# A change to a kernel

A Trainium2 kernel in raw Bass. Each change is traced through the code before it is run; then its result is given, and at the end why.

## The inputs

From the reference program:

~~~python
D_MODEL = 1024
BATCH = 1
SEQ = 512
DEPTH = 1
DEC_BATCH = 8
DEC_SEQ = 1
PAST_LEN = 1024
PAGE_SIZE = 128
HEAD_DIM = 64
POOL_WINDOWS = (2, 4, 8, 16)
POOL_WIDTH = D_MODEL // 4
POOL_GROUP = POOL_WIDTH // len(POOL_WINDOWS)
POOL_STATE = max(POOL_WINDOWS) - 1
NSA_WIDTH = D_MODEL // 2
NSA_HEADS = NSA_WIDTH // HEAD_DIM
NSA_KV_HEADS = 2
NSA_REP = NSA_HEADS // NSA_KV_HEADS
N_BRANCH = 3
CMP_BLOCK = 32
CMP_STRIDE = 16
CMP_HIDDEN = 2 * HEAD_DIM
SEL_BLOCK = 64
SEL_TOPK = 16
CMP_PER_SEL = SEL_BLOCK // CMP_STRIDE
WINDOW = 512
FORCE_BONUS = 1000.0
MEM_LEN = 256
MEM_WIDTH = D_MODEL - POOL_WIDTH - NSA_WIDTH
MEM_HEADS = 4
MEM_HEAD_DIM = MEM_WIDTH // MEM_HEADS
ROPE_DIM = HEAD_DIM // 4
ROPE_THETA = 500000.0
N_EXPERT_GROUPS = 4
EXPERTS_PER_GROUP = 8
TOP_K_INNER = 2
EXPERT_FF = 512
Q_BLOCK = 128
N_KV_SLOTS = 4
NSA_KV_WIDTH = N_BRANCH * 2 * NSA_KV_HEADS * HEAD_DIM
GATE_WIDTH = NSA_HEADS * N_BRANCH
EPS = 1e-6
~~~

The reference program's inputs, by name, type and shape:

~~~text
x_prompt: float32 [1, 512, 1024]
x_sample: float32 [8, 1, 1024]
cache_kv: float32 [1, 80, 128, 4, 2, 64]
cache_win: float32 [1, 8, 512, 2, 2, 64]
state_pool: float32 [1, 8, 15, 256]
cache_mem_kv: float32 [1, 8, 256, 2, 4, 64]
page_table: int32 [8, 8]
mem_prompt: float32 [1, 256, 1024]
g_attn: float32 [1, 1024]
w_in: float32 [1, 1024, 1816]
g_q: float32 [1, 64]
g_k: float32 [1, 3, 64]
pe_cmp: float32 [1, 2, 32, 64]
w_cmp1: float32 [1, 2, 2048, 128]
w_cmp2: float32 [1, 2, 128, 64]
w_pool: float32 [1, 4, 64, 64]
s_pool: float32 [1, 256]
g_mem: float32 [1, 1024]
w_mem_kv: float32 [1, 1024, 512]
g_mq: float32 [1, 64]
g_mk: float32 [1, 64]
g_mix: float32 [1, 1024]
w_out: float32 [1, 1024, 1024]
g_ffn: float32 [1, 1024]
w_router1: float32 [1, 1024, 4]
b_router1: float32 [1, 4]
w_router2: float32 [1, 1024, 4, 8]
b_router2: float32 [1, 4, 8]
w_gate: float32 [1, 4, 8, 1024, 512]
w_up: float32 [1, 4, 8, 1024, 512]
w_down: float32 [1, 4, 8, 512, 1024]
~~~

## The kernel

This version passes the check below. Parts that the changes do not touch are left out, as marked.

~~~python
from contextlib import ExitStack
import concourse.bass as bass
from concourse import mybir
F32 = mybir.dt.float32
BF16 = mybir.dt.bfloat16
I32 = mybir.dt.int32
U32 = mybir.dt.uint32
ALU = mybir.AluOpType
ACT = mybir.ActivationFunctionType
AX = mybir.AxisListType
P = 128
D = 1024
KD = D // P
T = 512
NB = 8
PAST = 1024
PAGE = 128
HD = 64
R, G = 4, 2
# ... lines 20 to 27 left out
TILES = T // P
ROWS = [P] * TILES + [NB]
NC_P = T // 16 - 1
NC_S = PAST // 16 - 1
NSEQ = NB + 1
N_ITEMS = 2 + TILES + 1
ORDER = [0, 1, NB] + list(range(2, NB))
HALVES = [(s, hf) for s in ORDER for hf in range(2 if s < NB else 1)]
KP = ORDER.index(NB)
U0, Q0, K0, M0, V0, G0 = 0, 256, 768, 1152, 1408, 1792
ZW = 1816
ZC = ZW // 4
NG = (V0 - Q0) // HD
# ... lines 41 to 44 left out
CAP = 64
NTOK = T + NB
# ... lines 47 to 49 left out
UNIT = KD * FF
# ... lines 51 to 71 left out
C_LAST = C_HALF + 1
# ... lines 73 to 79 stand in the diff
C_PST = C_BAND + 12 * P
C_PDG = C_PST + 4 * NB
BW = C_PDG + 4 * NB
def constants():
# ... lines 84 to 93 left out
    for t in range(5):
        pos = (t * P + i if t < TILES else np.full(P, PAST)).astype(np.float32)
# ... lines 96 to 99 left out
    for w, win in enumerate(WINDOWS):
# ... lines 101 to 103 left out
        before = ((tout + P - tin < win) & (tout + P - tin > 0)) / np.float32(win)
# ... lines 105 to 126 left out
    turn, at = rank // 16, rank % 16
# ... lines 128 to 136 left out
        self.eng, self.sem, self.n = eng, sem, 0
    def then(self, ins):
        self.n += 1
        ins.then_inc(self.sem, 1)
        self.eng.wait_ge(self.sem, self.n)
class Kernel:
    def __init__(self, nc, ins, outs):
        self.nc, self.ins, self.outs = nc, ins, outs
# ... lines 145 to 160 left out
    def c(self, at, n, rows=P):
        return self.consts[0:rows, at:at + n]
    def front_parts(self, sizes):
        parts, at = [], 0
# ... lines 165 to 189 left out
        at = 6 * ZW + D + n_items * NG + 2 * KD
# ... lines 191 to 193 left out
        S = lambda n: self.sem(n, st)
        ident_in, consts_in, gains_in, head_in = S("ident_in"), S("consts_in"), S("gains_in"), S("head_in")
        win_in, wmem_in = [S(f"win_in{j}") for j in range(4)], [S(f"wmem_in{j}") for j in range(2)]
        x_in = [S(f"x_in{j}") for j in range(len(xin))]
# ... lines 198 to 200 left out
        ms_ready, rms_ready, sq_ready, gms_ready, grms_ready, z_done, stored = (S(n) for n in (
            "ms_ready", "rms_ready", "sq_ready", "gms_ready", "grms_ready", "z_done", "stored"))
# ... lines 203 to 207 left out
        xs = [I["mem"][j * P:(j + 1) * P, :] for j in range(2)] + [I["x"][t * P:t * P + ROWS[t], :] for t in tile_of[first:]]
# ... lines 209 to 351 left out
            def root(t):
                act.wait_ge(ms_ready, t + 1)
                nc.scalar.activation(stat[0:rows[t], t, 2:3], stat[0:rows[t], t, 1:2], ACT.Sqrt).then_inc(rms_ready, 1)
# ... lines 355 to 475 left out
        S = lambda n: self.sem(n, st)
# ... lines 477 to 479 left out
        xk, KsT, KwT, KmT, gxk, _, xv, gxv, _, Q, Qm, w2, w2pad, imp, scb, sst, kTn, gat, g64, hbias, zb, _, winK, memK = self.front_parts(
            (3072, 1024, 512, 512, NG3, 182, 3072, NG3, 290, NB * 72, 2 * NB * 36, 128, 256, 96, 64, 16, 16, 24, 3, 2, 256, 35, 1024, 1024))
# ... lines 482 to 506 left out
        ps, z = self.ps, self.z
        sel0, win0, misc, hid, cmp_ = ps[:, 0:2, :], ps[:, 2, :], ps[:, 3, :], ps[:, 6, :], ps[:, 7, :]
        kcT, vc = self.kcT, self.vc
        smp = TILES
        units = {s: 8 if s < NB else 2 for s in ORDER}
# ... lines 512 to 537 left out
            def out(s):
                for u in range(1, units[s], 2):
                    dve.wait_ge(turned, first[s] + u + 1)
                    if u < 4:
                        dst = XT[u % 2][:, slot_of[s], :, :, 32 * (u // 2):32 * (u // 2) + 32]
                        src = ps[:, 5, :].rearrange("p (g m r) -> p g r m", g=G, r=8)
                    else:
                        dst = KsT[:, 512:1024] if u == 5 else KmT[:, :, :].rearrange("p a n -> p (a n)")
                        src = ps[:, 5, :]
                    nc.vector.tensor_copy(dst, src).then_inc(out_d, 1)
# ... lines 548 to 587 left out
            def peak(j, rows, src, mark):
                ch.then(nc.vector.tensor_reduce(sst[0:rows, j, 0:1], src, AX.X, ALU.max))
                ch.then(nc.vector.tensor_scalar(sst[0:rows, j, 1:2], sst[0:rows, j, 0:1], -SCALE, None, ALU.mult))
                marks[mark] = ch.n
# ... lines 592 to 728 left out
            def out(s):
                for u in range(0, units[s], 2):
                    act.wait_ge(turned, first[s] + u + 1)
                    if u < 4:
                        dst = XT[u % 2][:, slot_of[s], :, :, 32 * (u // 2):32 * (u // 2) + 32]
                        src = ps[:, 4, :].rearrange("p (g m r) -> p g r m", g=G, r=8)
                    else:
                        dst, src = KsT[:, 0:512] if u == 4 else KwT[:, :], ps[:, 4, :]
                    nc.scalar.copy(dst, src).then_inc(out_a, 1)
                if s + 2 < NB:
                    act.wait_ge(turned, first[s] + 8)
                    self.load_new_keys(act, s + 2)
# ... lines 741 to 833 left out
            def score(s, part):
                q = Q[:, 64 * s:64 * s + 64]
                if part == 0:
                    if s == 0:
                        pe.wait_ge(q_ready, 1)
                    pe.wait_ge(out_a, (first[s] + 8) // 2)
                    pe.wait_ge(out_d, (first[s] + 8) // 2)
                    nc.tensor.matmul(sel0[0:64, 0, :], q, KsT[:, 0:512], **add)
                    nc.tensor.matmul(win0[64:128, :], q, KwT[:, :], **add)
                elif part == 1:
                    nc.tensor.matmul(sel0[0:64, 1, :], q, KsT[:, 512:1024], **add)
                elif part == 2:
                    for a in range(2):
                        nc.tensor.matmul(misc[64:96, 128:384], Qm[:, a, 32 * s:32 * s + 32], KmT[:, a, :], **add)
                else:
                    for a in range(2):
                        ins = nc.tensor.matmul(misc[0:64, 64 + a:65 + a], q, kTn[:, a, s:s + 1], **add)
                    ins.then_inc(scored, 1)
# ... lines 852 to 983 left out
        (area, mT, mz, mkT, rms, state, w_pool, cols, w_router, gate, stt, sq, xin) = self.front_parts(
            (4 * D, KD * NTOK, 1024, 512, 256, 256, 128, 10, KD * 36, TILES * 24, 6 * 32, 8, 2 * D))
        self.area, self.late_room = area, mT
        self.mT = mT.rearrange("p (k n) -> p k n", k=KD)
# ... lines 988 to 991 left out
        self.state, self.cols = state, cols
# ... lines 993 to 997 left out
        self.w_out, self.rows_g, self.bands = w[:, 0:8192].rearrange("p (k n) -> p k n", k=KD), w[:, 8192:8192 + ROW], w[:, 8192 + ROW:8192 + ROW + BW]
        self.sqT = w[:, 8192 + ROW + BW:8192 + ROW + BW + D].rearrange("p (k n) -> p k n", k=KD)
        self.bands_in, self.mix_consts_in, self.cols_in, self.wout_in = (self.sem(n, self.stack) for n in ("bands_in", "mix_consts_in", "cols_in", "wout_in"))
        self.x4_in = [self.sem(f"x4_in{j}", self.stack) for j in range(TILES + 1)]
        self.rows4 = [self.xin4[:, 0, :], self.xin4[:, 1, :], self.xg[:, 0, :], self.xg[:, 1, :], self.bands[:, 0:D]]
    def kept(self):
        keep, NT = self.spare[:, HALF:], TILES + 1
        one, total, rank, pw, row = (keep[:, sum(KEEP[:j]):sum(KEEP[:j + 1])] for j in range(5))
        return one.rearrange("p (t k e) -> p t k e", t=NT, k=2), total, rank, pw.rearrange("p (t k) -> p t k", t=NT), row
    def load_mix(self, sp):
# ... lines 1008 to 1013 left out
        for i in range(2):
            sp.dma_start(self.rows4[i], I["x"][OUT_ORDER[i] * P:OUT_ORDER[i] * P + P, :]).then_inc(self.x4_in[i], 16)
        sp.dma_start(self.rows_g, I["mix_rows"][D:].partition_broadcast(P)).then_inc(self.wout_in, 16)
        for j in range(2):
            sp.dma_start(self.w_out[:, 4 * j:4 * j + 4, :], I["w_out"].rearrange("(k p) n -> p k n", k=KD)[:, 4 * j:4 * j + 4, :]).then_inc(self.wout_in, 16)
        sp.dma_start(self.w_router, I["w_router"].rearrange("(p k) n -> p k n", k=KD)).then_inc(self.wout_in, 16)
    def attend(self):
        nc, I, O = self.nc, self.ins, self.outs
        st = ExitStack()
        S = lambda n: self.sem(n, st)
        ps, z = self.ps, self.z
# ... lines 1025 to 1027 left out
        mT, mz, mkT, gate, stt, rms, cols, sqT = self.mT, self.mz, self.mkT, self.gate, self.stt, self.rms, self.cols, self.sqT
        probS = self.w_a[:, 0:8192].rearrange("p (b j n) -> p b j n", b=2, j=2)
        probM = self.w_a[:, 8192:10240].rearrange("p (b j n) -> p b j n", b=2, j=2)
        probC = self.w_a[:, 10240:10752].rearrange("p (b j n) -> p b j n", b=2, j=2)
        rT = self.w_a[:, 10752:10752 + 2 * NTOK].rearrange("p (a n) -> p a n", a=2)
        pT = self.xg.rearrange("p u (j n) -> p u j n", j=2)
        bands, state, w_pool = self.bands, self.state, self.w_pool
        rows_p = self.w_a[:, 7680:8192]
        spare = self.w_a[:, 10752 + 2 * NTOK:]
        rms_of = [spare[:, 0:96], rms, state.rearrange("p (j n) -> p j n", j=2), spare[:, 96:352].rearrange("p (j n) -> p j n", j=2), rms]
        ident, ones = self.c(C_ID, P), self.c(C_ONE, P)
        (mz_in, gclamp, gexp, steps, turned, out_a, out_d) = (S(n) for n in (
            "mz_in", "gate_clamped", "gate_exp", "attend_dve", "qk_turned", "qk_out_a", "qk_out_d"))
        (scores, peaks, exps, factors, weighed, weighed_d, p_turned, p_turned_d, pT_a, pT_d, valued, o_out) = (S(n) for n in (
# ... lines 1042 to 1049 stand in the diff
        for a in range(2):
# ... lines 1051 to 1053 left out
        pre.append(([mz[:, j, 128 * a:128 * a + 128] for a in range(2) for j in range(2)], mkT[:, :, :].rearrange("p a n -> p (a n)")))
# ... lines 1055 to 1080 stand in the diff
        def view(a, u):
            n, w, s = shape(u)
            return a[:, :, 0:n * s].rearrange("p j (n s) -> p j n s", n=n)[:, :, :, 0:w]
        def prob(u):
            t, kind, rs = units[u]
            n, w, s = shape(u)
            if kind == "cmp":
                return view(probC[:, t % 2, :, :], u)
# ... lines 1089 to 1094 stand in the diff
                sp.dma_start(mz[:, j, :], O["mem_p"][j * P:(j + 1) * P, :]).then_inc(mz_in, 16)
# ... lines 1096 to 1117 stand in the diff
                    pe.wait_ge(mz_in, 32)
# ... lines 1119 to 1123 left out
            def score(u):
                t, kind, rs = units[u]
# ... lines 1126 to 1130 left out
                if kind == "cmp":
                    for r in range(R):
                        for g in range(G):
                            hs = slice(64 * g, 64 * g + 64)
                            ins = nc.tensor.matmul(ps[:, b + g, 32 * r:32 * r + NC_P], qT[hs, r, q], self.kcT[hs, KP, 0:NC_P], start=True, stop=True)
                            last[g] = ins
                elif kind == "mem":
                    for h in range(MH):
                        hs = slice(64 * (h % 2), 64 * (h % 2) + 64)
# ... lines 1140 to 1142 left out
                else:
                    w = (t + 1) * P
                    for i, r in enumerate(rs):
                        for g in range(G):
                            hs = slice(64 * g, 64 * g + 64)
                            ins = nc.tensor.matmul(ps[:, b + g, w * i:w * i + w], qT[hs, r, q], kT[hs, int(kind == "win"), 0:w], start=True, stop=True)
# ... lines 1149 to 1151 left out
            def turn(v):
                t, kind, k = values[v]
                w = (t + 1) * P
                for j in (1, 0):
# ... lines 1156 to 1164 left out
                            ins = nc.tensor.transpose(ps[:, 4 + j, 128 * c:128 * c + 128], probS[:, int(kind == "win"), j, w * c + 128 * k:w * c + 128 * k + 128], ident)
                    ins.then_inc(p_turned_d if j else p_turned, 1)
            def value(v):
                t, kind, k = values[v]
# ... lines 1169 to 1185 stand in the diff
                        ins = nc.tensor.matmul(ps[hs, 6, :], self.vc[0:NC_P, KP, hs], pT[0:NC_P, v % 2, j, :], start=True, stop=False, skip_group_check=True)
                    elif kind == "mem":
                        for hp in range(2):
                            h = 2 * hp + j
                            for m in range(2):
                                c = 128 * (2 * hp + m)
                                ins = nc.tensor.matmul(ps[hs, 7, 128 * hp:128 * hp + 128], mz[:, m, 256 + 64 * h:320 + 64 * h], pT[:, v % 2, j, c:c + 128],
# ... lines 1193 to 1200 stand in the diff
                for w in range(4):
                    rows = slice(64 * (w % 2), 64 * (w % 2) + 64)
# ... lines 1203 to 1218 left out
            def pool_ssq():
                pe.wait_ge(y_squared, 2)
# ... lines 1221 to 1226 stand in the diff
                    out = ps[64 * (w % 2):64 * (w % 2) + 64, 7, half + NB * (w // 2):half + NB * (w // 2) + NB]
                    nc.tensor.matmul(out, state[0:n, 64 * w:64 * w + 64], bands[0:n, C_PST + NB * w:C_PST + NB * w + NB], start=True, stop=False, skip_group_check=True)
                    nc.tensor.matmul(out, z[0:NB, TILES, U0 + 64 * w:U0 + 64 * w + 64], bands[0:NB, C_PDG + NB * w:C_PDG + NB * w + NB], start=False, stop=True, skip_group_check=True)
                for c in range(6):
                    ins = nc.tensor.transpose(ps[:, 7, half + 32 + NB * c:half + 32 + NB * c + NB], self.o_s[:, P * c:P * c + P], self.consts[0:NB, C_ID:C_ID + NB])
                ins.then_inc(s_in_psum, 1)
            def sample_y():
                pe.wait_ge(rs_out, 1)
                for a in range(2):
                    for b in range(2):
                        rows = slice(64 * b, 64 * b + 64)
# ... lines 1238 to 1246 stand in the diff
                            ins = nc.tensor.matmul(ps[:, 7, half + 96 + NB * i:half + 96 + NB * i + NB], ones, sqT[:, k, 0:NB], start=(k == k0), stop=(k == k1 - 1), skip_group_check=True)
                else:
                    for i, (k0, k1) in enumerate(((2, 6), (6, 8))):
                        for k in range(k0, k1):
                            ins = nc.tensor.matmul(ps[:, 7, half + P * i:half + P * i + P], ones, sqT[:, k, :], start=(k == k0), stop=(k == k1 - 1), skip_group_check=True)
                ins.then_inc(ssq_in_psum, 1)
            pe.wait_ge(out_a, PRE_A)
            pe.wait_ge(out_d, PRE_D)
# ... lines 1255 to 1262 stand in the diff
                    for u in issued(v):
# ... lines 1264 to 1278 stand in the diff
            for n in range(1, len(pre), 2):
# ... lines 1280 to 1288 left out
            def peak(u):
                t, kind = units[u][0:2]
# ... lines 1291 to 1316 left out
            def factor(u):
# ... lines 1318 to 1329 left out
                if kind == "mem":
                    nc.vector.reciprocal(f, total).then_inc(factors, 1)
# ... lines 1332 to 1340 left out
                else:
                    nc.vector.tensor_tensor(pr, pr, f[:, n:2 * n].unsqueeze(2).broadcast_to([P, n, w]), ALU.mult).then_inc(weighed_d, 1)
# ... lines 1343 to 1363 stand in the diff
                else:
# ... lines 1365 to 1378 stand in the diff
                dve.wait_ge(p_turned_d, v + 1)
                if v >= 2:
                    dve.wait_ge(valued, v - 1)
                nc.vector.tensor_copy(pT[0:rows, v % 2, 1, :], ps[0:rows, 5, :]).then_inc(pT_d, 1)
            peak(0)
            peak(1)
# ... lines 1385 to 1413 stand in the diff
            for n in range(0, len(pre), 2):
                act.wait_ge(turned, n + 1)
                nc.scalar.activation(pre[n][1], ps[:, 4, :], ACT.Copy, scale=-SCALE if n in queries else 1.0).then_inc(out_a, 1)
            def exp(u):
                t, kind = units[u][0:2]
                b = 2 * (u % 2)
                act.wait_ge(peaks, u + 1)
                if u in before_u:
                    act.wait_ge(p_turned, before_u[u] + 1)
                pr, sc = prob(u), view(ps[:, b:b + 2, :], u)
                if kind == "cmp":
                    for j in range(2):
                        ins = nc.scalar.activation(pr[:, j, :, :], pr[:, j, :, :], ACT.Exp, scale=-1.0)
                else:
                    n = shape(u)[0]
                    for i in range(2 * n):
                        ins = nc.scalar.activation(pr[:, i // n, i % n, :], sc[:, i // n, i % n, :], ACT.Exp, bias=stt[:, u % 6, 0, i:i + 1],
                                                   scale=-1.0, accum_out=stt[:, u % 6, 2, i:i + 1])
                ins.then_inc(exps, 1)
            def weigh(u):
                n = shape(u)[0]
                act.wait_ge(factors, u + 1)
                pr = prob(u)[:, 0, :, :]
                for i in range(n):
                    ins = nc.scalar.activation(pr[:, i, :], pr[:, i, :], ACT.Copy, scale=stt[:, u % 6, 3, i:i + 1])
                ins.then_inc(weighed, 1)
            def take(v):
                kind = values[v][1]
                rows = NC_P if kind == "cmp" else P
                act.wait_ge(p_turned, v + 1)
# ... lines 1444 to 1466 stand in the diff
                    exp(u)
# ... lines 1468 to 1488 stand in the diff
        st = ExitStack()
        S = lambda n: self.sem(n, st)
        ps = self.ps
# ... lines 1492 to 1498 stand in the diff
        spread = self.sqT.rearrange("p k n -> p (k n)")
        room, at = self.front[:, 4 * D + KD * NTOK:], 0
# ... lines 1501 to 1504 left out
        prod, hot_tok, hot_w = (a.rearrange("p (t k e) -> p t k e", t=NT, k=2) for a in (prod, hot_tok, hot_w))
# ... lines 1506 to 1512 stand in the diff
        (steps, cleared, h_in_psum, hms, hroot, hn_ready, hT_in_psum, hT_ready, l_in_psum,
# ... lines 1514 to 1516 left out
        def sync(sp):
            sp.wait_ge(valued, NV)
            for i in range(2, NT):
                t = OUT_ORDER[i]
                sp.dma_start(xin[i][0:ROWS[t], :], I["x"][t * P:t * P + ROWS[t], :]).then_inc(x_in[i], 16)
            between = [(6, 7), (0, 1), (2,), (10,), (3,)]
# ... lines 1523 to 1529 stand in the diff
                    sp.wait_ge(h_in_psum, hcount[i])
# ... lines 1531 to 1543 left out
        def gpsimd(pool):
            pool.wait_ge(valued, NV)
# ... lines 1546 to 1553 left out
        def tensor(pe, last_ssq):
            ident = lambda n: self.consts[0:n, C_ID:C_ID + n]
# ... lines 1556 to 1566 stand in the diff
                        for k in range(KD):
                            ins = nc.tensor.matmul(ps[0:r, b + a, :], m[:, k, :], w_out[:, k, 512 * a:512 * a + 512], start=(k == 0), stop=(k == KD - 1))
                    ins.then_inc(h_in_psum, 1)
                else:
                    for k in range(KD):
                        for a in range(4):
                            ins = nc.tensor.matmul(ps[32 * a:32 * a + r, b, 0:256], m[:, k, :], w_out[:, k, 256 * a:256 * a + 256], start=(k == 0), stop=(k == KD - 1))
                            if k == KD - 1:
                                ins.then_inc(h_in_psum, 1)
            def turn_hn(i):
                r = ROWS[OUT_ORDER[i]]
                if i < NT - 1:
                    pe.wait_ge(hn_ready, i + 1)
                else:
                    pe.wait_ge(hg_ready, 1)
                if i >= 1:
                    pe.wait_ge(hT_ready, i)
                for k in range(KD):
                    ins = nc.tensor.transpose(ps[:, 4 + k // 4, 128 * (k % 4):128 * (k % 4) + r], hn[0:r, i % 2, k:D:KD], ident(r))
                ins.then_inc(hT_in_psum, 1)
            def router(i):
                r = ROWS[OUT_ORDER[i]]
                pe.wait_ge(hT_ready, i + 1)
                if i >= 2:
                    pe.wait_ge(l_out, i - 1)
                for k in range(KD):
                    ins = nc.tensor.matmul(ps[0:r, 6 + i % 2, 0:36], hT[:, i % 2, k, 0:r], w_router[:, k, :], start=(k == 0), stop=(k == KD - 1))
                ins.then_inc(l_in_psum, 1)
# ... lines 1595 to 1614 stand in the diff
# ... lines 1615 to 1635 left out
        def scalar(act):
# ... lines 1637 to 1642 left out
            for i, t in enumerate(OUT_ORDER):
                r = ROWS[t]
                if t == TILES:
                    act.wait_ge(h_in_psum, hcount[i])
# ... lines 1647 to 1653 left out
# ... lines 1654 to 1660 stand in the diff
# ... lines 1661 to 1668 left out
# ... lines 1669 to 1685 stand in the diff
                ch.then(nc.vector.reciprocal(sq[0:r, 3:4], sq[0:r, 1:2]))
                nc.vector.scalar_tensor_tensor(hn[0:r, i % 2, :], h[i][0:r, :], sq[0:r, 3:4], gf[0:r, :], ALU.mult, ALU.mult).then_inc(hn_ready, 1)
            def weigh_last():
                i, rows = NT - 1, hn[:, (NT - 1) % 2, :]
                dve.wait_ge(x_in[i], 16)
                dve.wait_ge(stored[i % 2], 32 * (i // 2))
                for a in range(2):
                    half = slice(512 * a, 512 * a + 512)
                    dve.wait_ge(h_in_psum, hcount[i] - 1 + a)
# ... lines 1695 to 1705 left out
            def logits(i):
                t = OUT_ORDER[i]
                dve.wait_ge(l_in_psum, i + 1)
                if i == NT - 1:
# ... lines 1710 to 1721 stand in the diff
            logits(NT - 1)
# ... lines 1723 to 1809 left out
    def load_unit(self, sp, u, parts=(0, 1)):
# ... lines 1811 to 1823 left out
    def experts(self):
        nc, I, O = self.nc, self.ins, self.outs
        st = ExitStack()
        S = lambda n: self.sem(n, st)
        ps, xg, xg_in, unit_in = self.ps, self.xg, self.xg_in, self.unit_in
        FH = FF // 2
        _, _, xT, gc, hh, yb = self.front_parts((UNIT, UNIT, 4 * KD * CAP, 2 * FH, 2 * FH, D))
# ... lines 1831 to 1846 left out
        NT = TILES + 1
# ... lines 1848 to 2112 left out
            self.w_a = sb("w_a", [P, 3 * KD * FF])
# ... lines 2114 to 2120 left out
            self.ps = self.stack.enter_context(nc.psum_tensor("ps", [P, 8, 512], F32))
# ... lines 2122 to 2192 left out
    ins = {k: nc.dram_tensor(f"in_{k}", v.shape, mybir.dt.from_np(v.dtype), kind="ExternalInput").ap() for k, v in arrays.items()}
# ... lines 2194 to 2202 left out
~~~

## The check

Each version is built for the chip and then run in the instruction-level simulator with its race detector on. The run must end, and the outputs must be finite and agree with the reference within bounds. A version can fail by a data race, a semaphore race, a deadlock, NaN or inf, wrong values, a read of memory that it has not written, or a refusal by the build. The simulator fills memory that was never written with NaN and refuses most reads of bytes that still belong to an earlier tile.

## Change 1, to the kernel above

~~~diff
--- before.py
+++ after.py
@@ -73,7 +73,8 @@
 C_SLOT = C_LAST + 1
 CW = C_SLOT + CAP
 FAR = 2048
-OUT_ORDER = [0, 1, TILES, 2, 3]
+TURN = [3, 2, 1, 0]
+OUT_ORDER = TURN[0:2] + [TILES] + TURN[2:]
 ROUTE = [(TILES + 1) * n for n in (36, 72, NEXP, 2 * NEXP, 2 * NEXP, 2 * NEXP, 2 * CAP)]
 KEEP = [2 * (TILES + 1) * NEXP, NEXP, 2 * (TILES + 1), 2 * (TILES + 1), NEXP]
 C_BAND = 0
@@ -1042,8 +1043,8 @@
             "scores", "peaks", "exps", "factors", "weighed", "weighed_d", "p_turned", "p_turned_d", "pT_a", "pT_d", "valued", "o_out"))
         (r_in_psum, rT_a, rT_d, y_in_psum, y_out, y_squared, s_in_psum, os_out, rs_out, ys_in_psum, ys_out) = (S(n) for n in (
             "r_in_psum", "rT_a", "rT_d", "y_in_psum", "y_out", "y_squared", "s_in_psum", "os_out", "rs_out", "ys_in_psum", "ys_out"))
-        (squared, ssq_in_psum, ms_ready, root_ready, normed) = (S(n) for n in (
-            "squared", "ssq_in_psum", "ms_ready", "root_ready", "normed"))
+        (squared, ssq_in_psum, ms_ready, root_ready, inverted, scaled, normed, piece_in_psum, piece_out, gained) = (S(n) for n in (
+            "squared", "ssq_in_psum", "ms_ready", "root_ready", "inverted", "scaled", "normed", "piece_in_psum", "piece_out", "gained"))
         pre = []
         for r in range(R):
             pre.append(([z[:, t, Q0 + 128 * r:Q0 + 128 * r + 128] for t in range(TILES)], qT[:, r, :]))
@@ -1055,26 +1056,45 @@
         queries = (0, 1, 2, 3, 6, 7)
         PRE_A, PRE_D = (len(pre) + 1) // 2, len(pre) // 2
         fit = [4, 2, 1, 1]
-        units = [(t, kind, rs) for t in range(TILES)
+        units = [(t, kind, rs) for t in TURN
                  for kind, rs in [("cmp", range(R))] + [("sel", range(r, r + fit[t])) for r in range(0, R, fit[t])]
                  + [("mem", range(R))] + [("win", range(r, r + fit[t])) for r in range(0, R, fit[t])]]
         NU = len(units)
-        values = [(t, kind, k) for t in range(TILES) for kind in ("cmp", "sel", "mem", "win") for k in range(t + 1 if kind in ("sel", "win") else 1)]
+        values = [(t, kind, k) for t in TURN for kind in ("cmp", "sel", "mem", "win") for k in range(t + 1 if kind in ("sel", "win") else 1)]
         NV = len(values)
         need = [max(u for u in range(NU) if units[u][0:2] == values[v][0:2]) for v in range(NV)]
         last_of = {values[v][0:2]: v for v in range(NV)}
-        end_of = [last_of[t, "win"] for t in range(TILES)]
+        end_of = [last_of[t, "win"] for t in TURN]
+        pos = [TURN.index(t) for t in range(TILES)]
         ahead = []
-        for t in range(TILES):
-            base, n, more, k = units.index((t, "cmp", range(R))), R // fit[t], R // fit[t + 1] + 1 if t + 1 < TILES else 0, t + 2
+        for p, t in enumerate(TURN):
+            base, n, more, k = units.index((t, "cmp", range(R))), R // fit[t], R // fit[TURN[p + 1]] + 1 if p + 1 < TILES else 0, t + 2
             ahead += [base + n + 1 - ((n + 1) * -p // k) for p in range(k)]
             ahead += [base + 2 * n + 2 - (more * -p // k) for p in range(k)]
         ahead.append(NU)
-        self.attend_sems = (valued, p_turned, o_out, normed, NV)
+        self.attend_sems = (valued, p_turned, o_out, scaled, normed, NV)
         issued = lambda v: range(ahead[v], ahead[v + 1])
-        before_u = {u: last_of[(t - (1 if kind in ("sel", "win") else 2), kind)] for u, (t, kind, _) in enumerate(units) if t >= (1 if kind in ("sel", "win") else 2)}
-        after_end = lambda n, v, tiles=range(TILES - 1): [t for t in tiles if end_of[t] + n == v]
+        back = lambda kind: 1 if kind in ("sel", "win") else 2
+        before_u = {u: last_of[(TURN[pos[t] - back(kind)], kind)] for u, (t, kind, _) in enumerate(units) if pos[t] >= back(kind)}
         half = 256
+        misc_at = {"ssq1": 12, "turn": 13, "y": 14, (0, 0): 16, (0, 1): 17, "ssq0": 18, (0, 2): 19, "ssq2": 20, (0, 3): 21,
+                   (1, 0): 24, (1, 1): 25, "ssq3": 26, (1, 2): 27, (1, 3): 28}
+        misc = list(misc_at)
+        misc_before = lambda v: sum(at < v for at in misc_at.values())
+        misc_in = lambda v: [m for m in misc if misc_at[m] == v]
+        ended = lambda v: sum(e < v for e in end_of)
+        squares = (1, 0, 2, 3, 4)
+        pieces = [m for m in misc if m not in ("turn", "y", "ssq0", "ssq1", "ssq2", "ssq3")]
+        def misc_read(eng, n):
+            use = misc[n - 1] if n else None
+            if use == "turn":
+                eng.wait_ge(os_out, 1)
+            elif use == "y":
+                eng.wait_ge(ys_out, 1)
+            elif use in pieces:
+                eng.wait_ge(piece_out, pieces.index(use) + 1)
+            elif use:
+                eng.wait_ge(ms_ready, squares.index(int(use[3])) + 2)
         def shape(u):
             t, kind, rs = units[u]
             return {"cmp": (4, NC_P, 32), "mem": (2, MEM, MEM)}.get(kind, (len(rs), (t + 1) * P, (t + 1) * P))
@@ -1089,6 +1109,13 @@
             if kind == "mem":
                 return view(probM[:, t % 2, :, :], u)
             return probS[:, int(kind == "win"), :, rs[0] * w:(rs[0] + n) * w].rearrange("p j (n s) -> p j n s", n=n)
+        def scaling(a, k):
+            if a == 0:
+                i = 0 if k < 2 else 1 if k < 6 else 2
+                return mT[:, k, T:NTOK], rms_of[0][:, 32 * i:32 * i + NB]
+            t = TURN[a - 1]
+            q = slice(t * P, t * P + P)
+            return mT[:, k, q], rows_p[:, q] if k < 2 else rms_of[a][:, 0 if k < 6 else 1, :]
         def sync(sp):
             sp.dma_start(self.bands, I["bands"]).then_inc(self.bands_in, 16)
             for j in range(2):
@@ -1096,22 +1123,38 @@
             self.load_mix(sp)
         def gpsimd(pool):
             def square(a):
-                pool.wait_ge(ssq_in_psum, a + 1)
+                pool.wait_ge(ssq_in_psum, squares.index(a) + 1)
                 if a == 0:
                     pool.wait_ge(os_out, 1)
                     pool.wait_ge(ys_out, 1)
                     nc.gpsimd.tensor_tensor(sqT[:, :, 0:NB], mT[:, :, T:NTOK], mT[:, :, T:NTOK], ALU.mult).then_inc(squared, 1)
                 else:
-                    t = a - 1
-                    pool.wait_ge(o_out, t + 1)
+                    t = TURN[a - 1]
+                    pool.wait_ge(o_out, a)
                     m = mT[:, 2:KD, t * P:t * P + P]
                     nc.gpsimd.tensor_tensor(sqT[:, 2:KD, :], m, m, ALU.mult).then_inc(squared, 1)
-            for v in range(NV):
-                if v == 5:
-                    square(0)
-                for t in after_end(2, v):
-                    square(t + 1)
-            square(TILES)
+            def scale(a, n):
+                pool.wait_ge(self.cols_in, 32)
+                q = slice(T, NTOK) if a == 0 else slice(TURN[a - 1] * P, TURN[a - 1] * P + P)
+                w = NB if a == 0 else P
+                m = mT[:, :, q]
+                nc.gpsimd.tensor_tensor(m, m, cols[:, 0:KD].unsqueeze(2).broadcast_to([P, KD, w]), ALU.mult).then_inc(gained, 1)
+                pool.wait_ge(inverted, n)
+                pool.wait_ge(gained, n)
+                for k0, k1 in ((0, 2), (2, 6), (6, 8)):
+                    by = scaling(a, k0)[1].unsqueeze(1).broadcast_to([P, k1 - k0, w])
+                    ins = nc.gpsimd.tensor_tensor(m[:, k0:k1, :], m[:, k0:k1, :], by, ALU.mult)
+                ins.then_inc(scaled, 1)
+            square(1)
+            pool.wait_ge(squared, 1)
+            scale(1, 1)
+            square(0)
+            square(2)
+            pool.wait_ge(squared, 3)
+            scale(0, 2)
+            scale(2, 3)
+            square(3)
+            square(4)
         def tensor(pe):
             for n, (srcs, _) in enumerate(pre):
                 if n == len(pre) - 1:
@@ -1169,17 +1212,13 @@
                 pe.wait_ge(pT_a, v + 1)
                 pe.wait_ge(pT_d, v + 1)
                 if kind == "cmp":
-                    if t == 0:
+                    if pos[t] == 0:
                         pe.wait_ge(ms_ready, 1)
                         pe.wait_ge(y_squared, 2)
                     else:
-                        pe.wait_ge(o_out, t)
+                        pe.wait_ge(o_out, pos[t])
                 if kind == "mem":
-                    if t == 0:
-                        pe.wait_ge(rs_out, 1)
-                        pe.wait_ge(os_out, 1)
-                    else:
-                        pe.wait_ge(ms_ready, t + 2)
+                    misc_read(pe, misc_before(v + 1))
                 for j in range(2):
                     hs = slice(64 * j, 64 * j + 64)
                     if kind == "cmp":
@@ -1193,8 +1232,12 @@
                                                        start=(m == 0), stop=(m == 1), skip_group_check=True)
                     else:
                         V = V0 + 128 * (1 if kind == "sel" else 2) + 64 * j
-                        ins = nc.tensor.matmul(ps[hs, 6, :], z[:, k, V:V + 64], pT[:, v % 2, j, :], start=False, stop=(v == end_of[t]), skip_group_check=True)
+                        ins = nc.tensor.matmul(ps[hs, 6, :], z[:, k, V:V + 64], pT[:, v % 2, j, :], start=False, stop=(v in end_of), skip_group_check=True)
                 ins.then_inc(valued, 1)
+            def misc_free(use):
+                misc_read(pe, misc.index(use))
+                if ended(misc_at[use]):
+                    pe.wait_ge(o_out, ended(misc_at[use]))
             def windows():
                 pe.wait_ge(self.bands_in, 16)
                 band = lambda w, j, n=P: bands[:, C_BAND + (3 * w + j) * P:C_BAND + (3 * w + j) * P + n]
@@ -1221,6 +1264,14 @@
                 for a in range(2):
                     ins = nc.tensor.matmul(ps[:, 6, :], ones, sqT[:, 4 * a:4 * a + 4, :].rearrange("p k n -> p (k n)"), start=(a == 0), stop=(a == 1))
                 ins.then_inc(ssq_in_psum, 1)
+            def piece(i, c):
+                t = OUT_ORDER[i]
+                if i == 0:
+                    pe.wait_ge(self.wout_in, 64)
+                pe.wait_ge(scaled, 2 * i + 1)
+                for k in range(KD):
+                    ins = nc.tensor.matmul(ps[:, 7, half:2 * half], mT[:, k, t * P:t * P + P], self.w_out[:, k, half * c:half * c + half], start=(k == 0), stop=(k == KD - 1))
+                ins.then_inc(piece_in_psum, 1)
             def sample_turn():
                 n = NB * STATE
                 for w in range(4):
@@ -1238,9 +1289,7 @@
                         ins = nc.tensor.matmul(ps[rows, 7, half + 16 + NB * a:half + 16 + NB * a + NB], w_pool[rows, a, :], rT[rows, a, T:NTOK], start=True, stop=True, skip_group_check=True)
                 ins.then_inc(ys_in_psum, 1)
             def ssq(a):
-                pe.wait_ge(squared, a + 1)
-                if a >= 1:
-                    pe.wait_ge(ms_ready, a + 1)
+                pe.wait_ge(squared, squares.index(a) + 1)
                 if a == 0:
                     for i, (k0, k1) in enumerate(((0, 2), (2, 6), (6, 8))):
                         for k in range(k0, k1):
@@ -1255,8 +1304,11 @@
             score(0)
             score(1)
             windows()
+            score(2)
             pool_proj()
+            score(3)
             pool_ssq()
+            score(4)
             for v in range(NV + 1):
                 if v < NV:
                     turn(v)
@@ -1264,15 +1316,21 @@
                         score(u)
                 if v >= 1:
                     value(v - 1)
-                if v == 1:
-                    sample_turn()
-                if v == 3:
-                    sample_y()
-                if v == 5:
-                    ssq(0)
-                for t in after_end(3, v):
-                    ssq(t + 1)
-            return lambda: ssq(TILES)
+                for use in misc_in(v):
+                    misc_free(use)
+                    if use == "turn":
+                        sample_turn()
+                    elif use == "y":
+                        sample_y()
+                    elif use in pieces:
+                        piece(*use)
+                    else:
+                        ssq(int(use[3]))
+            def last_ssq():
+                misc_read(pe, len(misc))
+                pe.wait_ge(o_out, TILES)
+                ssq(TILES)
+            return last_ssq
         def vector(dve):
             ch = Chain(dve, steps)
             nc.vector.tensor_scalar(gate[:, :, :], z[:, 0:TILES, G0:G0 + 24], -80.0, None, ALU.max).then_inc(gclamp, 1)
@@ -1343,21 +1401,14 @@
             def pool_ms():
                 dve.wait_ge(ssq_in_psum, 1)
                 nc.vector.tensor_scalar(rows_p, ps[:, 6, :], 1.0 / 256, EPS, ALU.mult, ALU.add).then_inc(ms_ready, 1)
-            def pool_scale():
-                dve.wait_ge(root_ready, 1)
-                ch.then(nc.vector.reciprocal(rows_p, rows_p))
-                for a in range(2):
-                    m = mT[:, a, 0:T]
-                    ins = nc.vector.scalar_tensor_tensor(m, m, cols[:, a:a + 1], rows_p, ALU.mult, ALU.mult)
-                ins.then_inc(normed, 1)
             def sample_raw():
                 dve.wait_ge(s_in_psum, 1)
                 nc.vector.tensor_copy(rT[:, :, T:NTOK], ps[:, 7, half:half + 2 * NB].rearrange("p (a n) -> p a n", a=2)).then_inc(rs_out, 1)
                 nc.vector.tensor_copy(mT[:, 2:KD, T:NTOK], ps[:, 7, half + 32:half + 32 + 6 * NB].rearrange("p (k n) -> p k n", k=6)).then_inc(os_out, 1)
             def ms(a):
-                dve.wait_ge(ssq_in_psum, a + 2)
+                dve.wait_ge(ssq_in_psum, squares.index(a) + 2)
                 if a == 4:
-                    dve.wait_ge(normed, 2)
+                    dve.wait_ge(scaled, 1)
                 if a == 0:
                     for i, n in enumerate((256, 512, 256)):
                         ins = nc.vector.tensor_scalar(rms_of[0][:, 32 * i:32 * i + NB], ps[:, 7, half + 96 + NB * i:half + 96 + NB * i + NB], 1.0 / n, EPS, ALU.mult, ALU.add)
@@ -1365,14 +1416,33 @@
                     for i, n in enumerate((512, 256)):
                         ins = nc.vector.tensor_scalar(rms_of[a][:, i, :], ps[:, 7, half + P * i:half + P * i + P], 1.0 / n, EPS, ALU.mult, ALU.add)
                 ins.then_inc(ms_ready, 1)
+            def invert(a):
+                dve.wait_ge(root_ready, squares.index(a) + 2)
+                ins = nc.vector.reciprocal(rms_of[a], rms_of[a])
+                if a >= 1:
+                    q = slice(TURN[a - 1] * P, TURN[a - 1] * P + P)
+                    ins = nc.vector.reciprocal(rows_p[:, q], rows_p[:, q])
+                return ins
             def scale(a):
-                dve.wait_ge(root_ready, a + 2)
-                ch.then(nc.vector.reciprocal(rms_of[a], rms_of[a]))
-                for k in range(0 if a == 0 else 2, KD):
-                    i = 0 if k < 2 else 1 if k < 6 else 2
-                    m = mT[:, k, T:NTOK] if a == 0 else mT[:, k, (a - 1) * P:a * P]
-                    ins = nc.vector.scalar_tensor_tensor(m, m, cols[:, k:k + 1], rms_of[0][:, 32 * i:32 * i + NB] if a == 0 else rms_of[a][:, i - 1, :], ALU.mult, ALU.mult)
+                ch.then(invert(a))
+                for k in range(KD):
+                    m, by = scaling(a, k)
+                    ins = nc.vector.scalar_tensor_tensor(m, m, cols[:, k:k + 1], by, ALU.mult, ALU.mult)
                 ins.then_inc(normed, 1)
+            def take_piece(i, c):
+                at = slice(half * c, half * c + half)
+                if c == 0:
+                    dve.wait_ge(self.x4_in[i], 16)
+                dve.wait_ge(piece_in_psum, 4 * i + c + 1)
+                nc.vector.tensor_tensor(self.rows4[i][:, at], ps[:, 7, half:2 * half], self.rows4[i][:, at], ALU.add).then_inc(piece_out, 1)
+            def take_misc(v):
+                for use in misc_in(v):
+                    if use == "turn":
+                        sample_raw()
+                    elif use in pieces:
+                        take_piece(*use)
+                    elif use != "y":
+                        ms(int(use[3]))
             def take(v):
                 kind = values[v][1]
                 rows = NC_P if kind == "cmp" else P
@@ -1385,29 +1455,32 @@
             factor(0)
             dve.wait_ge(r_in_psum, 2)
             nc.vector.tensor_copy(rT[:, 1, 0:T], ps[:, 7, :]).then_inc(rT_d, 1)
+            peak(2)
+            factor(1)
+            peak(3)
+            factor(2)
             pool_ms()
+            peak(4)
+            factor(3)
             for v in range(NV):
-                if v == 6:
-                    ms(0)
-                for t in after_end(4, v):
-                    ms(t + 1)
+                take_misc(v - 1)
                 take(v)
                 for u in issued(v):
                     peak(u)
                     factor(u - 1)
                     if u == NU - 1:
                         factor(u)
-                if v == 2:
-                    sample_raw()
-                if v == 9:
-                    dve.wait_ge(self.cols_in, 32)
-                    pool_scale()
-                if v == 14:
-                    scale(1)
-            scale(2)
-            scale(0)
+                if v == 15:
+                    invert(1).then_inc(inverted, 1)
+                if v == 23:
+                    invert(0).then_inc(inverted, 1)
+                    invert(2).then_inc(inverted, 1)
+            take_misc(NV - 1)
+            take_misc(NV)
+            dve.wait_ge(self.cols_in, 32)
+            scale(3)
             ms(TILES)
-            return (lambda: scale(3)), (lambda: scale(TILES))
+            return lambda: scale(TILES)
         def scalar(act):
             act.wait_ge(gclamp, 1)
             nc.scalar.activation(gate[:, :, :], gate[:, :, :], ACT.Exp, scale=-1.0).then_inc(gexp, 1)
@@ -1444,23 +1517,31 @@
                 if v >= 2:
                     act.wait_ge(valued, v - 1)
                 nc.scalar.copy(pT[0:rows, v % 2, 0, :], ps[0:rows, 4, :]).then_inc(pT_a, 1)
-            def out(t):
-                act.wait_ge(valued, end_of[t] + 1)
+            def out(p):
+                t = TURN[p]
+                act.wait_ge(valued, end_of[p] + 1)
+                misc_read(act, misc_before(end_of[p] + 1))
                 nc.scalar.copy(mT[:, 2:6, t * P:t * P + P], ps[:, 6, :].rearrange("p (k n) -> p k n", k=4))
                 nc.scalar.copy(mT[:, 6:8, t * P:t * P + P], ps[:, 7, 0:256].rearrange("p (k n) -> p k n", k=2)).then_inc(o_out, 1)
             def root(a):
-                act.wait_ge(ms_ready, a + 2)
+                act.wait_ge(ms_ready, squares.index(a) + 2)
                 nc.scalar.activation(rms_of[a], rms_of[a], ACT.Sqrt).then_inc(root_ready, 1)
             exp(0)
             exp(1)
             weigh(0)
             act.wait_ge(r_in_psum, 1)
             nc.scalar.copy(rT[:, 0, 0:T], ps[:, 6, :]).then_inc(rT_a, 1)
+            exp(2)
+            weigh(1)
             act.wait_ge(self.cols_in, 32)
             for a in range(2):
                 act.wait_ge(y_in_psum, a + 1)
                 nc.scalar.activation(mT[:, a, 0:T], ps[:, 6 + a, :], ACT.Copy, scale=cols[:, KD + a:KD + a + 1]).then_inc(y_out, 1)
                 nc.scalar.activation(sqT[:, 4 * a:4 * a + 4, :].rearrange("p k n -> p (k n)"), ps[:, 6 + a, :], ACT.Square, scale=cols[:, KD + a:KD + a + 1]).then_inc(y_squared, 1)
+            exp(3)
+            weigh(2)
+            exp(4)
+            weigh(3)
             for v in range(NV):
                 take(v)
                 for u in issued(v):
@@ -1468,21 +1549,24 @@
                     weigh(u - 1)
                     if u == NU - 1:
                         weigh(u)
-                if v == 4:
+                if "y" in misc_in(v - 1):
                     act.wait_ge(ys_in_psum, 1)
                     for a in range(2):
                         ins = nc.scalar.activation(mT[:, a, T:NTOK], ps[:, 7, half + 16 + NB * a:half + 16 + NB * a + NB], ACT.Copy, scale=cols[:, KD + a:KD + a + 1])
                     ins.then_inc(ys_out, 1)
-                for t in after_end(1, v):
-                    out(t)
-                if v == 8:
+                for p in range(TILES - 1):
+                    if end_of[p] + 1 == v:
+                        out(p)
+                if v == 14:
                     act.wait_ge(ms_ready, 1)
                     nc.scalar.activation(rows_p, rows_p, ACT.Sqrt).then_inc(root_ready, 1)
+                    root(1)
+                if v == 22:
                     root(0)
-                    root(1)
+                    root(2)
+            root(3)
             out(TILES - 1)
-            for a in range(2, TILES + 1):
-                root(a)
+            root(4)
         return st, (sync, gpsimd, vector, scalar, tensor)
     def mix(self):
         nc, I, O = self.nc, self.ins, self.outs
@@ -1492,7 +1576,7 @@
         NT = TILES + 1
         mT, w_out, w_router, rows_g = self.mT, self.w_out, self.w_router, self.rows_g
         wout_in, x_in = self.wout_in, self.x4_in
-        valued, p_turned, o_out, normed, NV = self.attend_sems
+        valued, p_turned, o_out, scaled, normed, NV = self.attend_sems
         h = xin = self.rows4
         hn = self.area[:, 0:2 * D].rearrange("p (j n) -> p j n", j=2)
         hT = self.area[:, 2 * D:4 * D].rearrange("p (j k t) -> p j k t", j=2, k=KD)
@@ -1506,7 +1590,7 @@
         slot_hot = slot_hot.rearrange("p (n s) -> p n s", s=CAP)
         one, total, rank, pw, row = self.kept()
         sq = self.sq
-        hcount = [sum(4 if t == TILES else 1 + (t == OUT_ORDER[-1]) for t in OUT_ORDER[:i + 1]) for i in range(NT)]
+        hcount = [sum(4 if t == TILES else 1 + (t == OUT_ORDER[-1]) for t in OUT_ORDER[2:i + 1]) for i in range(NT)]
         stored = [S(f"h_stored{j}") for j in range(2)]
         names = ("mix_dve", "cleared", "h_in_psum", "hms", "hroot", "hn_ready", "hT_in_psum", "hT_ready", "l_in_psum",
                  "l_out", "lclear", "lexp", "hg_ready", "pair_ready", "cnt_in_psum", "tot_in_psum", "h_read", "h_copied", "hot_ready", "hot_w_ready", "table_in_psum", "w_table_in_psum", "table_ready")
@@ -1523,7 +1607,8 @@
             for i, t in enumerate(OUT_ORDER):
                 r = ROWS[t]
                 if i == 2:
-                    sp.wait_ge(normed, TILES + 1)
+                    sp.wait_ge(scaled, 3)
+                    sp.wait_ge(normed, 1)
                 if i == 3:
                     sp.wait_ge(stored[1], 32)
                 if i == NT - 1:
@@ -1556,11 +1641,12 @@
             def out_proj(i, cols=(0, 1)):
                 t = OUT_ORDER[i]
                 r, b = ROWS[t], 2 * (i % 2)
-                pe.wait_ge(normed, i + 2)
-                if i == 0:
-                    pe.wait_ge(wout_in, 64)
-                if i >= 2:
-                    pe.wait_ge(h_read, i - 1)
+                if t == TILES:
+                    pe.wait_ge(scaled, 2)
+                else:
+                    pe.wait_ge(normed, i - 2)
+                if i >= 4:
+                    pe.wait_ge(h_read, i - 3)
                 m = mT[:, :, t * P:t * P + r]
                 if t < TILES:
                     for a in cols:
@@ -1595,20 +1681,20 @@
             def stay_awake(n):
                 for _ in range(n):
                     nc.tensor.matmul(ps[:, 3, :], self.c(C_ONE, P), self.consts[:, 0:512], start=True, stop=True)
-            out_proj(0)
+            out_proj(2)
             last_ssq()
-            pe.wait_ge(o_out, TILES)
-            for i in range(1, NT - 1):
-                out_proj(i)
-                if i >= 2:
-                    router(i - 2)
-                turn_hn(i - 1)
-            out_proj(NT - 1, (0,))
-            router(NT - 3)
-            turn_hn(NT - 2)
-            out_proj(NT - 1, (1,))
-            router(NT - 2)
-            turn_hn(NT - 1)
+            out_proj(3)
+            turn_hn(0)
+            router(0)
+            turn_hn(1)
+            out_proj(4, (0,))
+            router(1)
+            turn_hn(2)
+            router(2)
+            turn_hn(3)
+            out_proj(4, (1,))
+            router(3)
+            turn_hn(4)
             stay_awake(1)
             router(NT - 1)
             stay_awake(6)
@@ -1654,7 +1740,7 @@
             route(NT - 1)
             act.wait_ge(lclear, 1)
             nc.scalar.activation(ro[:, :, 0:5], ro[:, :, 0:5], ACT.Exp).then_inc(lexp, 1)
-        def vector(dve, late_scales):
+        def vector(dve, last_scale):
             ch = Chain(dve, steps)
             dve.wait_ge(cleared, 2)
             dve.wait_ge(wout_in, 64)
@@ -1669,17 +1755,21 @@
             def norm_h(i):
                 t = OUT_ORDER[i]
                 r, b = ROWS[t], 2 * (i % 2)
-                dve.wait_ge(h_in_psum, hcount[i])
-                dve.wait_ge(x_in[i], 16)
+                if i >= 2:
+                    dve.wait_ge(h_in_psum, hcount[i])
+                    dve.wait_ge(x_in[i], 16)
                 if i >= 2:
                     dve.wait_ge(stored[i % 2], 32 * (i // 2))
-                if t < TILES:
+                if i < 2:
+                    pass
+                elif t < TILES:
                     nc.vector.tensor_tensor(h[i][0:r, :].rearrange("p (a n) -> p a n", a=2), ps[0:r, b:b + 2, :],
                                             xin[i][0:r, :].rearrange("p (a n) -> p a n", a=2), ALU.add).then_inc(h_read, 1)
                 else:
                     dve.wait_ge(h_copied, 1)
                     nc.vector.tensor_tensor(h[i][0:r, :], spread[0:r, :], xin[i][0:r, :], ALU.add).then_inc(h_read, 1)
-                dve.wait_ge(h_read, i + 1)
+                if i >= 2:
+                    dve.wait_ge(h_read, i - 1)
                 ch.then(nc.vector.tensor_tensor_reduce(hn[0:r, i % 2, :], h[i][0:r, :], h[i][0:r, :], 1.0, 0.0, ALU.mult, ALU.add, sq[0:r, 2:3]))
                 nc.vector.tensor_scalar(sq[0:r, 0:1], sq[0:r, 2:3], 1.0 / D, EPS, ALU.mult, ALU.add).then_inc(hms, 1)
                 dve.wait_ge(hroot, i + 1)
@@ -1710,12 +1800,14 @@
                     nc.vector.scalar_tensor_tensor(lg[:, t, :], ps[:, 6 + i % 2, 0:36], sq[:, 3:4], br, ALU.mult, ALU.add).then_inc(l_out, 1)
                     return
                 nc.vector.tensor_tensor(lg[0:ROWS[t], t, :], ps[0:ROWS[t], 6 + i % 2, 0:36], br[0:ROWS[t], :], ALU.add).then_inc(l_out, 1)
-            for i in range(NT - 1):
-                norm_h(i)
-                if i < 2:
-                    late_scales[i]()
-                if i >= 1:
-                    logits(i - 1)
+            norm_h(0)
+            last_scale()
+            norm_h(1)
+            norm_h(2)
+            logits(0)
+            norm_h(3)
+            logits(1)
+            logits(2)
             weigh_last()
             logits(NT - 2)
             scale_last()
~~~

### Trace

1. The hunks, in the diff's order.
   - `TURN = [3, 2, 1, 0]`, `OUT_ORDER = [3, 2, 4, 1, 0]`.
   - New semaphores `inverted, scaled, piece_in_psum, piece_out, gained`.
   - `units`, `values`, `end_of`, `ahead`, `before_u` are rebuilt on `TURN`. `misc_at` schedules the users of the upper half of PSUM bank 7.
   - `scaling(a, k)` reads `rows_p` or `rms_of`.
   - GpSimd gets `scale` on `mT`.
   - TensorE gets early scores 2 to 4, `misc_free`, `piece` and new waits in `value`.
   - VectorE loses `pool_scale` and gains `invert`, `take_piece`, `take_misc`. ScalarE moves the roots to v 14 and 22.
   - In `mix`, tiles 3 and 2 come ready from the pieces, and `h_read`, `hcount` and the waits are renumbered.

2. Tables. Units: t=3 has 0..9, t=2 10..19, t=1 20..25, t=0 26..29, so NU=30. Values: t=3 0..9, t=2 10..17, t=1 18..23, t=0 24..27, so NV=28 and `end_of=[9,17,23,27]`. `ahead` = 5,6,7,8,9 | 10,11,12,13,14 | 15,17,18,19 | 20,21,22,23 | 23,24,25 | 26,27,28 | 28,29 | 30,30, then 30. Units 0..4 go before the loop, which matches the added `score(2..4)`, `peak(2..4)` and `exp(2..4)`.

3. Is any turn ahead of its unit? `turn(1)` needs unit 4, and `weigh(4)` comes with u=5 at v=0. `turn(6)` needs 9, weighed with u=10 at v=5. `turn(15)` needs 19, weighed with u=20 at v=14. `turn(27)` needs 29, weighed at v=25 by `if u == NU - 1`. All close.

4. Is a probability buffer overwritten too early by the next tile? `probC` and `probM` go by `t % 2`, and `back` gives 2 places: t=1 follows t=3, the same parity. For `probS`, unit 11 waits for `last_of[3,"sel"]`=4, i.e. `p_turned` ≥ 5, and unit 16 waits for 10. `act.wait_ge(p_turned, before_u[u] + 1)` closes it between tiles.

5. Does anything else live in `probS`? `probS` is `w_a[:, 0:8192]` as b, j, n = 2, 2, 2048. `rows_p = self.w_a[:, 7680:8192]` is unchanged. The win half (b=1) is 4096..8191 and its j=1 is 6144..8191. For t=3, w=512 and unit 9 has rs[0]=3, so `probS[:, 1, :, rs[0]*w:(rs[0]+n)*w]` takes n 1536..2047. At j=1 that is columns 7680..8191, exactly `rows_p`. At t=2, w=384 reaches only n 1535, so only t=3 touches it.

6. When are those bytes live? `pool_ms()` writes `rows_p` on VectorE before the loop. `exp(9)` runs on ScalarE at v=4, since `issued(4)` is {9}, and writes both j. `factor(9)` multiplies j=1 in place at v=5, when unit 10 is issued. Only at `v == 14` does ScalarE run `nc.scalar.activation(rows_p, rows_p, ACT.Sqrt)`, and `invert(1)` takes the reciprocal at v=15. No line writes the pool mean squares again. The old code scaled at v=9 while t=3 came last; the new order puts t=3 first.

7. Is that overwrite reported as a race? `pool_ms` raises `ms_ready`. `value(0)` on TensorE waits `ms_ready` ≥ 1, then raises `valued`, and ScalarE's `take(2)` waits `valued` ≥ 1 before `exp(9)`. Write after write is therefore ordered. For the later side, the j=1 product raises `weighed_d`, the turns of v=6..9 read it, and `take(14)` waits for `p_turned` ≥ 15 before the Sqrt. `turn` emits j=1 before j=0, and MATMULs complete in program order, as the Trainium skill's TensorE page states, so `p_turned` covers both reads. No conflict among these accesses stays unordered; the value is simply lost.

8. What stands there at v=14? It holds the weighed window probabilities of tile 3, for query 384+p and key 0..511. Keys after the query are causally masked; for partition 0 that is keys 385..511. The mask lines in `peak` are left out, but a softmax mask of this kind gives Exp results of 0, and the product with the factor keeps 0. Sqrt gives 0, and `nc.vector.reciprocal(rows_p[:, q], rows_p[:, q])` with q=384..511 for a=1 gives inf.

9. Where does inf go? `scaling(1, k)` returns `rows_p[:, q]` for k<2, and GpSimd's `scale(1, 1)` multiplies `mT[:, 0:2, 384:512]` by it. `piece(0, c)` contracts all 128 partitions of those columns, so nearly every token of tile 3 meets an infinite factor. `take_piece` adds the result into `rows4[0]`, the residual row. Were the masked entries tiny but non-zero, the result would be finite and wrong.

10. Does the misc chain deadlock before that? ssq1 at TensorE v=12 needs `squared` 1, which needs `o_out` 1 from `out(0)` at ScalarE v=10. turn at 13 needs `ms_ready` 2, from VectorE at v=13. `value(14)` waits `ys_out`, given by ScalarE at v=15 after `take(15)`, whose turn precedes `value(14)`. `piece(0,0)` at 16 needs `scaled` 1, from `inverted` 1 at VectorE v=15, from `root_ready` 2 at ScalarE v=14. No cycle.

11. The later ones: ssq0 at 18 needs `squared` 2, available after `scale(1,1)`. `out(1)` at v=18 reads `piece_out` 2, set at VectorE v=18. ssq2 at 20 needs `squared` 3. `root(0)` and `root(2)` at 22 need `ms_ready` 3 and 4, set by v=21. Pieces (1,c) from 24 need `scaled` 3, after `inverted` 3 at v=23. ssq3 at 26 needs `squared` 4 and `o_out` 3. `piece(1,3)` at 28 waits `o_out` 4, and `out(3)` needs only `piece_out` 7. `last_ssq` then needs `squared` 5. The chain ends.

12. Is bank 7 shared unsafely? A piece starts with `start=True`, which clears bits over the bank. The mem value groups open and close inside one `value` call, so no group is open. VectorE and ScalarE readers are kept from TensorE writes by `misc_read` and the `o_out` wait in `misc_free`, and from each other by `misc_read(act, ...)` in `out`.

13. `mix` counts: `hcount` from index 2 is 0, 0, 4, 5, 7. `h_read` is raised first at i=2 and awaited as i−1. `out_proj(4)` waits `h_read` 1 before reusing banks 0 and 1. `normed` ≥ 1 for i=3 comes from `scale(3)`, and ≥ 2 for i=4 from `last_scale`. These agree.

14. Weighing. This fault is certain on every schedule: unit 9 overwrites `rows_p` between `pool_ms` and its Sqrt. It is ordered, so no race is expected. With masked zeros the reciprocal becomes inf and spreads through tile 3's output rows; finite wrong values are the lesser possibility, depending on the unseen mask. The forecast is inf or NaN.

Verdict before the run: it produces NaN or inf (chance of passing: 3 in 100).

### Result

The version produced NaN or inf.

~~~text
NonfiniteError: w_a has 16750 nonfinite elements, 51.116943359375%
~~~

## Trying a fix

Steps 5 to 9 found it. `w_a` holds `rows_p`; the count fits 32768 elements, the [128, 2, 128] `by` of `scale(1, 1)`. The 16750 are 8375 doubled: 8128 masked keys plus likely 247 underflows. `rT[:, 0, 0:T]` is dead before `pool_ms`; `last_scale` extends the life.

~~~diff
--- before.py
+++ after.py
@@ -1034,5 +1034,5 @@
         pT = self.xg.rearrange("p u (j n) -> p u j n", j=2)
         bands, state, w_pool = self.bands, self.state, self.w_pool
-        rows_p = self.w_a[:, 7680:8192]
+        rows_p = rT[:, 0, 0:T]
         spare = self.w_a[:, 10752 + 2 * NTOK:]
         rms_of = [spare[:, 0:96], rms, state.rearrange("p (j n) -> p j n", j=2), spare[:, 96:352].rearrange("p (j n) -> p j n", j=2), rms]
@@ -1609,5 +1609,5 @@
                 if i == 2:
                     sp.wait_ge(scaled, 3)
-                    sp.wait_ge(normed, 1)
+                    sp.wait_ge(normed, 2)
                 if i == 3:
                     sp.wait_ge(stored[1], 32)
~~~

`pool_ms` waits for a matmul issued after `pool_proj`, the last likely reader of those columns; sample writes start at column T. Waiting for `normed` 2 keeps later loads off until `last_scale` has read `rows_p`, and that scale needs no later store, so no cycle appears. The risk lies in left-out lines: a load at i 0 or 1, or a GpSimd write, might touch these columns. A hidden second fault is possible. Chance of passing: 77 in 100.

The patched version passed the check.

The pass confirms that the overwrite of `rows_p` was the fault, and the patch cures it; the patched version was not run on a chip. That `normed` 2 is needed was not tested alone and rests on left-out lines. The wait stands before the sync queue's work from i = 2 on. The pass shows no deadlock from it.

## Why change 1 failed

The rule comes from the code: a value must stay in place from its write to its last read. The passing kernel used the same bytes, but `pool_scale()` ran at v=9 and tile 3 came last, so the row was dead before the overwrite. The accesses are ordered by semaphores, so a chip would lose the same value (not run).

The trace in hindsight. Steps 5 and 6 decided it, and they hold. Step 8 rested on left-out mask lines ("a softmax mask of this kind gives Exp results of 0"); the count in the message supports it and settles the doubt between inf and finite wrong values. The patched version keeps the `misc` chain unchanged, and its pass supports steps 10 to 13: no deadlock or race there in the simulator. No second fault showed.

To carry over. When a change reverses the order in which tiles use a shared buffer, or moves the last read of a value laid over it, list every alias of those columns and recompute, for each tile, whether its write now falls between the value's write and its last read.
